# A change to a kernel

A Trainium2 kernel in Tile. Each change is traced through the code before it is run; then its result is given, and at the end why.

## The inputs

From the reference program:

~~~python
D_MODEL = 2048
BATCH = 1
SEQ = 256
DEPTH = 2
N_A_LAYERS = DEPTH // 2
N_B_LAYERS = DEPTH - N_A_LAYERS
N_META = 16
D_FF = 4 * D_MODEL
GDN_HEAD_DIM = 128
GDN_QK_HEADS = D_MODEL // 128
GDN_V_HEADS = 2 * GDN_QK_HEADS
GDN_QK_DIM = GDN_QK_HEADS * GDN_HEAD_DIM
GDN_V_DIM = GDN_V_HEADS * GDN_HEAD_DIM
GDN_CONV_DIM = 2 * GDN_QK_DIM + GDN_V_DIM
GDN_IN_DIM = GDN_CONV_DIM + GDN_V_DIM + 2 * GDN_V_HEADS
GDN_CONV_K = 4
CHUNK = 64
DIFF_HEADS = D_MODEL // 256
DIFF_QK_DIM = 128
DIFF_V_DIM = 2 * DIFF_QK_DIM
DIFF_Q_DIM = DIFF_HEADS * 2 * DIFF_QK_DIM
DIFF_KV_DIM = DIFF_Q_DIM + DIFF_HEADS * DIFF_V_DIM
ROT_DIM = DIFF_QK_DIM // 4
ROPE_THETA = 500000.0
Q_BLOCK = 128
EPS = 1e-6
kernel_name = 'yoco_gdn_diffattn_hybrid'
_drawn_inputs = setup_inputs
def setup_inputs(seed: int = 0) -> dict:
    key = jax.random.key(seed)
    ks = jax.random.split(key, 17)
    f32 = jnp.float32
    def dense(k, shape, fan_in):
        return jax.random.normal(k, shape, f32) * fan_in ** -0.5
    def gain(k, shape):
        return 1.0 + 0.05 * jax.random.normal(k, shape, f32)
    x = jax.random.normal(ks[0], (BATCH, SEQ, D_MODEL), f32)
    meta_tokens = jax.random.normal(ks[1], (N_META, D_MODEL), f32)
    norm_gains = gain(ks[2], (DEPTH, 4, D_MODEL))
    mlp_w_up = dense(ks[3], (DEPTH, D_MODEL, D_FF), D_MODEL)
    mlp_w_down = dense(ks[4], (DEPTH, D_FF, D_MODEL), D_FF)
    gdn_w_in = dense(ks[5], (N_A_LAYERS, D_MODEL, GDN_IN_DIM), D_MODEL)
    gdn_conv_w = dense(ks[6], (N_A_LAYERS, GDN_CONV_K, GDN_CONV_DIM), GDN_CONV_K)
    gdn_a_log = jnp.log(jax.random.uniform(ks[7], (N_A_LAYERS, GDN_V_HEADS), f32, 1.0, 16.0))
    dt = jnp.exp(jax.random.uniform(ks[8], (N_A_LAYERS, GDN_V_HEADS), f32,
                                    math.log(1e-3), math.log(1e-1)))
    gdn_dt_bias = dt + jnp.log(-jnp.expm1(-dt))
    gdn_o_norm = gain(ks[9], (N_A_LAYERS, GDN_HEAD_DIM))
    gdn_w_out = dense(ks[10], (N_A_LAYERS, GDN_V_DIM, D_MODEL), GDN_V_DIM)
    kv_norm = gain(ks[11], (D_MODEL,))
    w_kv = dense(ks[12], (D_MODEL, DIFF_KV_DIM), D_MODEL)
    diff_w_q = dense(ks[13], (N_B_LAYERS, D_MODEL, DIFF_Q_DIM), D_MODEL)
    diff_lambda = 0.1 * jax.random.normal(ks[14], (N_B_LAYERS, 4, DIFF_QK_DIM), f32)
    diff_subln = gain(ks[15], (N_B_LAYERS, DIFF_V_DIM))
    diff_w_o = dense(ks[16], (N_B_LAYERS, DIFF_HEADS * DIFF_V_DIM, D_MODEL), DIFF_HEADS * DIFF_V_DIM)
    return {'x': x, 'meta_tokens': meta_tokens, 'norm_gains': norm_gains,
            'mlp_w_up': mlp_w_up, 'mlp_w_down': mlp_w_down,
            'gdn_w_in': gdn_w_in, 'gdn_conv_w': gdn_conv_w, 'gdn_a_log': gdn_a_log,
            'gdn_dt_bias': gdn_dt_bias, 'gdn_o_norm': gdn_o_norm, 'gdn_w_out': gdn_w_out,
            'kv_norm': kv_norm, 'w_kv': w_kv, 'diff_w_q': diff_w_q, 'diff_lambda': diff_lambda,
            'diff_subln': diff_subln, 'diff_w_o': diff_w_o}
def setup_inputs(seed=0):
    import zlib
    import numpy as np
    out = dict(_drawn_inputs(seed))
    spreads = {}
    factors = {'diff_lambda': 14.21}
    for name, (base, spread) in spreads.items():
        noise = np.random.default_rng([zlib.crc32(name.encode()), seed]).standard_normal(out[name].shape)
        drawn = base * np.exp(spread * noise) if base else spread * noise
        out[name] = __import__('jax').numpy.asarray(drawn.astype(out[name].dtype))
    for name, factor in factors.items():
        out[name] = (out[name] * factor).astype(out[name].dtype)
    return out
~~~

## The kernel

This version passes the check below. Parts that the changes do not touch are left out, as marked.

~~~python
import heapq
import math
from contextlib import ExitStack
import concourse.bass as bass
import concourse.tile as tile
from concourse import mybir
from concourse._compat import with_exitstack
from concourse.masks import make_identity
F32 = mybir.dt.float32
F32R = mybir.dt.float32r
I32 = mybir.dt.int32
AF = mybir.ActivationFunctionType
ALU = mybir.AluOpType
AX = mybir.AxisListType
P = 128
D = 2048
KT = D // P
HD = D // 2
NM = 16
SEQ = 256
L = SEQ + NM
EPS = 1e-6
CH = [(0, 128), (128, 128), (256, 16)]
NB = 8
# ... lines 25 to 29 left out
TQ = HB * NM
# ... lines 31 to 57 left out
class Flow:
    def __init__(self):
        self.now, self.n, self.heap = 0.0, 0, []
    def add(self, gen, wait=0.0):
        self.n += 1
        heapq.heappush(self.heap, (self.now + wait, self.n, gen))
        self.tick(0.0)
    def step(self):
        due, _, gen = heapq.heappop(self.heap)
# ... lines 67 to 71 left out
    def tick(self, dt):
        end = self.now + dt
        while self.heap and self.heap[0][0] <= end:
            self.step()
        self.now = end
    def until(self, done):
        while not done():
            self.step()
@with_exitstack
def trunk(ctx: ExitStack, tc: tile.TileContext, a):
    nc = tc.nc
    const = ctx.enter_context(tc.tile_pool(name="const", bufs=1))
    wpool = ctx.enter_context(tc.tile_pool(name="wpool", bufs=3))
    accp = ctx.enter_context(tc.tile_pool(name="accp", bufs=1))
    xpool = ctx.enter_context(tc.tile_pool(name="xpool", bufs=1))
    npool = ctx.enter_context(tc.tile_pool(name="npool", bufs=2))
# ... lines 88 to 101 left out
    ring = {"held": [], "row": [], "i": 0, "pools": [wpool] * 3, "spare": []}
    flow = Flow()
    halves_of, kept = {}, []
    def halves_tile(pool, tag):
        ring[tag] = ring.get(tag, -1) + 1
# ... lines 107 to 118 left out
    def load_w(src, how=None, raw=None):
        raw = load_raw(src, raw)
        his, los = [], []
        with tc.high_priority() if how is None else ExitStack():
            for q in range(2):
                part = raw[:, q * HD:(q + 1) * HD]
# ... lines 125 to 132 left out
                upper = nc.scalar.activation(hi, part, AF.Copy)
                way = "v" if how is None else how[q]
                if way == "held":
                    if ring["square"].ins.engine == upper.ins.engine:
                        in_order(upper, ring["square"])
                    ring["held"].append((lo, part, hi))
                else:
                    eng = nc.gpsimd if way == "g" else nc.vector
                    inst = eng.tensor_tensor(lo, part, hi.bitcast(F32), ALU.subtract)
# ... lines 142 to 146 left out
    def mm3(ps, hi, lo, w0, xh, xl, nk, k0, N, part=slice(None), after=None, pair=True):
        both = halves_of[id(xh)] if pair and 2 * N <= 512 else None
        for k in range(nk)[part]:
# ... lines 150 to 152 left out
            if both is not None:
# ... lines 154 to 156 left out
                one = nc.tensor.matmul(ps[:, :2 * N].rearrange("p (t n) -> p t n", t=2), wh, both[:, :, k0 + k, :N],
# ... lines 158 to 160 left out
                ring["mm"] = one
            else:
                one = nc.tensor.matmul(ps[:, :N], wh, rh, start=(k == 0), stop=False)
                nc.tensor.matmul(ps[:, :N], wl, rh, start=False, stop=False)
                ring["mm"] = nc.tensor.matmul(ps[:, :N], wh, rl, start=False, stop=(k == nk - 1))
            if k == 0 and after is not None:
                in_order(one, after)
            flow.tick(3 * N / 2400.0)
    def whole(out, ps, N, pair=True):
# ... lines 170 to 172 left out
        return nc.scalar.copy(out, ps[:, :N])
    def in_order(inst, last):
        tc.add_manual_dep(inst.ins, last.ins.name, NOSYNC, reason="order")
    def warm(bank, n, after):
        for _ in range(n):
            inst = nc.tensor.matmul(bank[:, 512 - P:], ident, ident, start=True, stop=True)
# ... lines 179 to 188 left out
    def add_ss(ss, src, m, N, eng, bank=None):
        if m == 0:
            ss.append(npool.tile([P, L], F32, tag="ss", name="ss", bufs=1))
            return [nc.scalar.activation(ss[0][:, :N], src, AF.Square)]
# ... lines 193 to 196 left out
        if m < KT - NSQ or eng is nc.gpsimd or bank is not None:
            one = nc.scalar.activation(sq[:, :N], src, AF.Square)
        else:
            one = nc.vector.tensor_tensor(sq[:, :N], src, src, ALU.mult)
            eng = nc.vector
        if m == KT - 1:
            ss.append(sq)
            return [one]
        return [one, eng.tensor_tensor(ss[0][:, :N], ss[0][:, :N], sq[:, :N], ALU.add)]
    def squares(m, N, ss, acc, gi, after=None, bank=None):
# ... lines 207 to 209 left out
        if m < PRE[gi // 2]:
            nc.scalar.activation(acc[:, m, :N], acc[:, m, :N], AF.Copy, scale=gains[:, gi, m:m + 1])
        if after is not None and m > 0:
            tc.add_manual_dep(inst, after.ins.name, NOSYNC, reason="order")
    ALL, LATE = CH, CH[:2]
    def token_means(ss, at, pool, e=None, after=None, idle=None):
        n = len(at)
        pst = pool.tile([P, 512], F32, tag="s", name="pst")
        last = nc.tensor.matmul(pst[:, :n], ident, (eps if e is None else e)[:, :n], start=True, stop=False)
        if after is not None or "mm" in ring:
            in_order(last, ring["mm"] if after is None else after)
        for i, part in enumerate(ss):
# ... lines 222 to 228 stand in the diff
        ring["pst"] = last
        return pst[:, :n]
    def token_rstd(x):
        return rsqrt(x, "rsn", [P, x.shape[1]])
    def new_rows(pool):
        return pool.tile([P, 512], F32, tag="s", name="psr")
    def to_rows(y, at, psr, after=None):
# ... lines 236 to 242 stand in the diff
        return psr
    def rows_copy(psr):
        r = ring["p"].tile([P, L], F32, tag="rstd", name="rstd", bufs=1)
        nc.scalar.copy(r, psr[:, :L])
        return r
    def split_scaled(hi, lo, src, g):
        nc.scalar.activation(hi, src, AF.Copy, scale=g)
        nc.vector.scalar_tensor_tensor(lo, src, g, hi.bitcast(F32), ALU.mult, ALU.subtract)
    def load_const(name, shape):
# ... lines 252 to 259 left out
    xt = x0.tile([P, KT, L], F32, name="xt")
# ... lines 261 to 263 left out
    ident = const.tile([P, P], F32, name="ident")
    make_identity(nc, ident)
    inv = const.tile([P, 1], F32, name="inv")
    nc.gpsimd.memset(inv, 1.0 / D)
# ... lines 268 to 273 left out
    one = tri[:, P - 1:P]
# ... lines 275 to 278 left out
    nc.sync.dma_start(abias, a["abias"].broadcast_to([P, 2, 32]))
    xh, xl = halves_tile(xpool, "x2")
    r0 = npool.tile([P, L], F32, tag="ss", name="r0", bufs=1)
    unscaled = {}
    with tc.tile_pool(name="ps0", bufs=2, space=bass.MemoryType.PSUM) as ps0:
# ... lines 284 to 286 left out
        sq4 = [v0.tile([P, 4, L], F32, tag="sq4", name="sq4", bufs=4) for _ in quarters]
        with tc.high_priority():
            for i, q in enumerate(quarters):
                nc.scalar.activation(sq4[i], xt[:, q, :], AF.Square)
# ... lines 291 to 296 left out
        def plain(m, ks):
            for k in ks:
# ... lines 299 to 306 left out
        with tc.high_priority():
            psr = to_rows(y, ALL, new_rows(ps0))
            nc.scalar.copy(r0, psr[:, :L])
            for q in quarters:
                nc.vector.tensor_tensor(xt[:, q, :], xg[:, q, :], psr[:, None, :L].broadcast_to([P, 4, L]), ALU.mult)
                nc.scalar.copy(xh[:, q, :], xt[:, q, :])
# ... lines 313 to 316 left out
    with tc.tile_pool(name="lam", bufs=1) as lp:
        lamb = lp.tile([P, 4, P], F32, name="lamb")
        nc.sync.dma_start(lamb, a["lamb"].broadcast_to([P, 4, P]))
# ... lines 320 to 337 left out
    pss = ctx.enter_context(tc.tile_pool(name="pss", bufs=8 - PSM, space=bass.MemoryType.PSUM))
# ... lines 339 to 349 left out
    def add_normed(ss, N, gi, nxt, e=None, out=None):
        with tc.high_priority():
            at = ALL if N == L else LATE
            r1 = new_rows(pss)
            y = token_rstd(token_means(ss, at, pss, e, ring["mm"], r1))
            to_rows(y, at, r1, ring["pst"])
        groups, sums = GROUPS if out is None else GROUPS_OUT, {}
        if out is not None:
            for m in ONPE_OUT:
                sums[m] = psm.tile([P, 512], F32, tag="m", name="ps_sum")[:, :N]
                in_order(nc.tensor.matmul(sums[m], ident, hT[:, m, L - N:], start=True, stop=False), ring["psr"])
# ... lines 361 to 370 left out
        def gained(m):
            put("a", nc.scalar.activation(acc[:, m, :N], acc[:, m, :N], AF.Copy, scale=gains[:, gi, m:m + 1]))
        def scaled(m):
# ... lines 374 to 380 left out
            put("v", nc.vector.tensor_tensor(ts["tile"][:, m % 4:m % 4 + n, :N], acc[:, m:m + n, :N],
                                             r1[:, None, :N].broadcast_to([P, n, N]), ALU.mult))
        def added(m):
            key, eng = ("v", nc.vector) if m in (ONDVE if out is None else ONDVE_OUT) else ("g", nc.gpsimd)
            h = hT[:, m, t0:]
            if m in sums:
                nc.tensor.matmul(sums[m], ident, ts[m][:, :N], start=False, stop=True)
                put("a", nc.scalar.copy(h, sums[m]))
            else:
                put(key, eng.tensor_tensor(h, h, ts[m][:, :N], ALU.add))
            if nxt is not None:
# ... lines 392 to 394 left out
                else:
                    xs[m] = pss.tile([P, 512], F32, tag="s", name="x_ps")[:, :L - s0]
                    put("a", nc.scalar.activation(xs[m], hT[:, m, s0:], AF.Copy, scale=gains[:, g, m:m + 1]))
                    put("a", nc.scalar.copy(hi[:, m, :L - s0], xs[m]))
# ... lines 399 to 413 left out
        for m in range(KT + 2):
# ... lines 415 to 422 left out
            if m == HELD and ring["held"]:
                lo, part, hi = ring["held"].pop(0)
                put("v", nc.vector.tensor_tensor(lo, part, hi.bitcast(F32), ALU.subtract))
# ... lines 426 to 438 left out
        return halves_tile(xpool, "x2")
    def mlp(layer, N, xh, xl, ahead):
        at = ALL if N == L else LATE
        e = npool.tile([P, len(at)], F32, tag="eps_q2", name="eps_q2")
        NP_ = 8
        def eps_q2(ss):
            q2 = token_means(ss, at, pss)
            nc.scalar.activation(e, q2, AF.Square, scale=EPS ** 0.5)
            yield
        flow.add(stream_squares(N, eps_q2))
        yh, yl = new_y()
        def up(p):
            for i in range(8):
# ... lines 452 to 457 left out
                mm3(ps, hi, lo, 0, xh, xl, KT, 0, N, after=warm(ps, WARM[2], ring["psr"]) if p + i == 0 else None,
# ... lines 459 to 461 left out
                if pair and 2 * N <= 512:
                    nc.scalar.copy(v[:, :N], ps[:, N:2 * N])
                    nc.vector.tensor_tensor(v[:, :N], v[:, :N], ps[:, :N], ALU.add)
                    nc.vector.scalar_tensor_tensor(v[:, :N], v[:, :N], 0.0, v[:, :N], ALU.max, ALU.mult)
                    nc.scalar.copy(yh[:, q, :N], v[:, :N])
                else:
                    nc.scalar.activation(v[:, :N], ps[:, :N], AF.Relu)
                    nc.scalar.activation(yh[:, q, :N], v[:, :N], AF.Square)
# ... lines 470 to 496 left out
    wide_raw = xpool.tile([P, 2 * KT * L + EDGE], F32, tag="x2", name="wide_raw")
# ... lines 498 to 504 left out
    add_normed(ssm, L, 3, (qh, ql, 4, NM), e)
# ... lines 506 to 508 left out
    add_normed(ssm, SEQ, 5, (xh, xl, 6, NM))
# ... lines 510 to 512 left out
def gdn(ctx, tc, a, e):
# ... lines 514 to 516 left out
    psk = ctx.enter_context(tc.tile_pool(name="psk", bufs=PSK, space=bass.MemoryType.PSUM))
    ident, one, tri, gdnc, onorm, abias = (e[k] for k in ("ident", "one", "tri", "gdnc", "onorm", "abias"))
    load_w, mm3, rsqrt, xh, xl, new_acc, ssm = (e[k] for k in ("load_w", "mm3", "rsqrt", "xh", "xl", "new_acc", "ssm"))
    squares, flow, r0 = e["squares"], e["flow"], e["r0"]
    gc = ctx.enter_context(tc.tile_pool(name="gc", bufs=1))
# ... lines 522 to 526 left out
        ps = psm.tile([P, 512], F32, tag="m", name="ps_in")
        mm3(ps, hi, lo, 0, xh, xl, KT, 0, L)
        return ps
    gt = ctx.enter_context(tc.tile_pool(name="gt", bufs=2))
    LATE = CH[:2]
    gk = ctx.enter_context(tc.tile_pool(name="gk", bufs=4))
    def work(name):
        return gt.tile([P, HB, P], F32, tag="g1", name=name, bufs=G1)
    def gate_tile(name):
        return work(name).rearrange("p h i -> p (h i)")[:, :L]
    nat = gc.tile([P, 3, 64], F32, name="ba_nat")
    nc.vector.memset(nat[:, 2, :], 0.0)
    gnat, ngG, eG, neG, eGL, eLast = (
        gc.tile([P, 2, 3, 32] if i == 0 else [P, 3, 32], F32, name=name)
        for i, name in enumerate(("gnat", "ngG", "eG", "neG", "eGL", "eLast")))
# ... lines 542 to 555 stand in the diff
        nc.scalar.activation(nea, alog, AF.Exp)
        nc.vector.tensor_tensor(gn, gn, dtb, ALU.add)
        nc.vector.scalar_tensor_tensor(u, gn, -1.0, gn, ALU.mult, ALU.max)
        nc.scalar.activation(u, u, AF.Exp, scale=-1.0)
        nc.vector.tensor_scalar(bt, bt, -1.0, 87.0, ALU.mult, ALU.min)
        nc.scalar.activation(bt, bt, AF.Exp)
        nc.vector.tensor_scalar(s, u, 2.0, None, ALU.add)
        nc.vector.reciprocal(s, s)
        nc.vector.tensor_tensor(s, s, u, ALU.mult)
        nc.vector.tensor_tensor(s2, s, s, ALU.mult)
# ... lines 566 to 574 left out
        nc.sync.dma_start(b_dram, bt[:NM, 2, :])
# ... lines 576 to 579 left out
        for c, (o, n) in enumerate(CH):
            nc.tensor.matmul(pgv[:, 0, c, :], tri, gn[:, c, :], start=True, stop=True)
            nc.tensor.matmul(pgv[:, 1, c, :], one.broadcast_to([P, P]), gn[:, c, :], start=True, stop=True)
            nc.tensor.matmul(pr[:32, o:o + n], gn[:n, c, :], tri[:n, :n], start=True, stop=True)
        nc.scalar.copy(gnat, pgv)
        rows = gate_tile("g_rows")[:32]
        nc.scalar.copy(rows, pr[:32, :L])
        nc.sync.dma_start(g_dram, rows)
        by_head = lambda t: t.rearrange("i (b h) -> h i b", h=HB)
        for h in range(HB):
            nc.sync.dma_start(beta3[NM * h:NM * h + NM], by_head(b_dram)[h])
            for t in range(2):
                q = TQ * t + NM * h
                nc.sync.dma_start(G3[q:q + NM], g_dram[:, 256:L].rearrange("(b h) i -> h i b", h=HB)[h])
# ... lines 594 to 600 left out
        nc.scalar.activation(eG3, G3, AF.Exp)
        nc.vector.tensor_scalar(neG3, eG3, -1.0, None, ALU.mult)
        nc.vector.tensor_scalar(G3, G3, -1.0, None, ALU.mult)
        gated.append(True)
    G3, eG3, neG3 = (gc.tile([P, NB], F32, name=name) for name in ("G3", "eG3", "neG3"))
    beta3 = gc.tile([TQ, NB], F32, name="beta3")
    b_dram = dram.tile([NM, 32], F32, name="b_dram", bufs=1)
    g_dram = dram.tile([32, L], F32, name="g_dram", bufs=1)
    flow.add(decays(proj(96)))
    gain_h = gc.tile([P, 1], F32, name="gain_h")
# ... lines 611 to 618 stand in the diff
        ac = gt.tile([P, L], F32, tag="g272", name="cv_a", bufs=GB)
        x = ps
        if m in unscaled:
            x = gt.tile([P, L], F32, tag="g272", name="cv_x", bufs=GB)
            nc.vector.tensor_tensor(x, ps[:, :L], r0, ALU.mult)
        nc.scalar.activation(ac, x[:, :L], AF.Copy, scale=gdnc[:, m, 3:4])
        for j in (2, 1, 0):
            sh = 3 - j
            nc.vector.scalar_tensor_tensor(ac[:, sh:], x[:, :L - sh], gdnc[:, m, j:j + 1], ac[:, sh:],
                                           ALU.mult, ALU.add)
        th = ps[:, :L]
        nc.scalar.activation(th, ac, AF.Tanh, scale=0.5)
        nc.vector.scalar_tensor_tensor(out, th, 1.0, ac, ALU.add, ALU.mult)
    def forward(na, xt):
        parts, w, n = xt.shape
        tmp = gt.tile([parts, w, n], F32, tag="fw_t", name="fw_t", bufs=1)
        for i in range(1, n):
            b = na[:, None, 0:i + 1, i].broadcast_to([parts, w, i + 1])
            nc.vector.tensor_tensor(tmp[:, :, 0:i + 1], xt[:, :, 0:i + 1], b, ALU.mult)
            nc.vector.tensor_reduce(xt[:, :, i], tmp[:, :, 0:i + 1], AX.X, ALU.add)
# ... lines 639 to 645 stand in the diff
        kn = g["kn"] = gk.tile([P, 2, 2, P], F32, tag="kn", name="kn", bufs=2)
        def stats(h, t):
            yield SLACKST
            pk = psk.tile([P, 512], F32, tag="k", name="ps_kn")
            for c, (o, n) in enumerate(LATE):
                nc.tensor.transpose(pk[:n, c * P:(c + 1) * P], kq[:, h, t, o:o + n], ident)
            if t == 0:
                nc.scalar.copy(kn[:, :, h, :], pk[:, :256].rearrange("p (c d) -> p c d", d=P))
            for c, (o, n) in enumerate(LATE):
                sq = gt.tile([P, P], F32, tag="dec", name="sqk", bufs=2)
                i = 4 * (1 - t) + 2 * c + h
                nc.scalar.activation(sq[:n], pk[:n, c * P:(c + 1) * P], AF.Square, accum_out=st[:n, i:i + 1])
            if (h, t) == (1, 0):
                yield from products(b, g, st)
        for h in range(2):
            for t, m in ((1, 2 * b + h), (0, 16 + 2 * b + h)):
                ps = proj(m)
                conv_silu(ps, m, kq[:, h, t, :])
                flow.add(stats(h, t))
        return g
    def products(b, g, st):
        kq, prev = g["kq"], g["prev"]
        while not gated or prev and not prev["laid"]:
            yield 1.0
        kc = gk.tile([P, 2, HB, NM], F32, tag="kc", name="kc", bufs=1)
        for t in range(2):
            nc.scalar.copy(kc[:, t].rearrange("p (h r) i -> p h r i", r=2),
                           kq[:, :, t, 256:L][:, :, None, :].broadcast_to([P, 2, 2, NM]))
        kc = kc.rearrange("p t h i -> p (t h i)")
        yield UGAP
        pk = psk.tile([P, 512], F32, tag="k", name="ps_kn")
        nc.tensor.transpose(pk[:, :P], kc, ident)
        sq = gt.tile([P, P], F32, tag="dec", name="sqk", bufs=2)
        nc.scalar.activation(sq, pk[:, :P], AF.Square, accum_out=st[:, 8:9])
        nc.vector.tensor_scalar(st, st, 4 * EPS, None, ALU.add)
        rs = rsqrt(st, "rsg", [P, 9])
        rq = g["rq"] = gk.tile([P, 9], F32, tag="sc_rq", name="sc_rq", bufs=2)
        negc = gk.tile([P, 9], F32, tag="sc_nc", name="sc_nc", bufs=2)
        sup = g["sup"] = gk.tile([P, 2, 2, 2], F32, tag="sc_sup", name="sc_sup", bufs=2)
        nk = g["nk"] = gk.tile([P, 5], F32, tag="sc_nk", name="sc_nk", bufs=2)
        r2 = gt.tile([P, 5], F32, tag="r2", name="r2")
        nc.vector.reciprocal(r2, st[:, 4:9])
        by_pair = lambda t: t.rearrange("p (c h) -> p c h", h=2)[:, :, :, None].broadcast_to([P, 2, 2, 2])
# ... lines 689 to 691 left out
        nc.vector.scalar_tensor_tensor(negc[:TQ, 8:9], beta3[:, b:b + 1], -1.0, r2[:TQ, 4:5], ALU.mult, ALU.mult)
# ... lines 693 to 696 left out
        gb = gt.tile([P, HB, L], F32, tag="gb", name="gb", bufs=1)
        nc.sync.dma_start(gb, g_dram[None, HB * b:HB * b + HB, :].broadcast_to([P, HB, L]))
        gbm = gb[:, :, 0:256].rearrange("p h (c i) -> p h c i", i=P)
        nc.gpsimd.affine_select(gbm, gbm, pattern=[[0, HB], [0, 2], [1, P]], base=0, channel_multiplier=-1,
                                compare_op=ALU.is_ge, fill=NEG)
        gb3 = gb[:TQ, :, 256:L]
        nc.gpsimd.affine_select(gb3, gb3, pattern=[[NM, HB], [1, NM]], base=0, channel_multiplier=-1,
                                compare_op=ALU.is_ge, fill=NEG)
        nc.gpsimd.affine_select(gb3, gb3, pattern=[[-NM, HB], [0, NM]], base=0, channel_multiplier=1,
                                compare_op=ALU.is_ge, fill=NEG)
        scr = dram.tile([2, HB, 8, NM, NM], F32, name="scr")
        scr3 = dram.tile([HB, NM, NM], F32, name="scr3")
        UA = g["UA"] = []
        for c, (o, n) in enumerate(CH):
# ... lines 711 to 720 stand in the diff
                                               dec[:, None, :].broadcast_to([TQ, 2, TQ]), ALU.mult, ALU.mult)
                yield UGAP
                for h in range(HB):
                    q = slice(NM * h, NM * h + NM)
                    nc.sync.dma_start(scr3[h], ua[q, 0, q])
                break
            ua = gk.tile([P, HB, 2, P], F32, tag="UA", name="UA", bufs=3)
            UA.append(ua)
            for h in range(2):
                pu = psk.tile([P, 512], F32, tag="k", name="ps_u")
                pu_v = pu[:n, 0:2 * n].rearrange("p (t i) -> p t i", t=2)
                nc.tensor.matmul(pu_v, kq[:, h, 0, o:o + n], kq[:, h, :, o:o + n], start=True, stop=True)
                for r in range(2):
                    hv = 2 * h + r
                    dec = gt.tile([P, P], F32, tag="dec", name="dec", bufs=2)
                    nc.scalar.activation(dec[:n, :n], gb[:n, hv, o:o + n], AF.Exp,
                                         bias=ngG[:n, c, HB * b + hv:HB * b + hv + 1])
                    nc.vector.scalar_tensor_tensor(ua[:, hv], pu_v, negc[:n, 4 * c + hv:4 * c + hv + 1],
                                                   dec[:n, None, :n].broadcast_to([n, 2, n]), ALU.mult, ALU.mult)
                yield UGAP
            for bl in range(8):
                q = slice(NM * bl, NM * bl + NM)
                nc.sync.dma_start(scr[c, :, bl].rearrange("h j i -> j h i"), ua[q, :, 0, q])
            below(ua, NM)
        g["laid"] = True
        while prev and not prev["free"]:
# ... lines 747 to 749 left out
        while g["values"] < HB:
            yield 1.0
        yield from core(b, g)
    def below(ua, n):
        um = ua[:, :, 0, :].rearrange("p h (b i) -> p h b i", i=n)
        nc.gpsimd.affine_select(um, um, pattern=[[0, HB], [n, P // n], [0, n]], base=-1, channel_multiplier=-1,
                                compare_op=ALU.is_ge, fill=0.0)
    def solve(scr, scr3):
        nb = 2 * HB * 8
        na = gt.tile([nb + HB, NM, NM], F32, tag="na", name="na", bufs=1)
        xt = gt.tile([nb + HB, NM, NM], F32, tag="xt", name="xt", bufs=1)
        diag = lambda t: t.rearrange("p j i -> p (j i)")[:, 0:NM * NM:NM + 1]
# ... lines 762 to 767 left out
        scr2 = dram.tile([nb, NM, NM], F32, name="scr2")
        scr4 = dram.tile([HB, NM, NM], F32, name="scr4")
        nc.sync.dma_start(scr2, xt[:nb])
        nc.sync.dma_start(scr4, xt[nb:])
        for bl in range(8):
            q = slice(NM * bl, NM * bl + NM)
            nc.sync.dma_start(DT[q, :, :, q].rearrange("p c h j -> p (c h) j"),
                              scr2.rearrange("(x b) m j -> b m x j", b=8)[bl])
        for h in range(HB):
            q = slice(NM * h, NM * h + NM)
            nc.sync.dma_start(DT3[q, q], scr4[h])
    def values(b, g):
        nv = g["nv"] = []
        def turned(hv, vt):
            yield SLACK
            while "nk" not in g or g["prev"] and g["prev"]["chunk"] < 2:
                yield 1.0
            if not nv:
                nv.extend(gk.tile([P, HB, P], F32, tag="nv", name="nv", bufs=2) for _ in LATE)
                nv.append(gk.tile([TQ, P], F32, tag="nv3", name="nv3", bufs=2))
            pv = psk.tile([P, 512], F32, tag="k", name="ps_v")
            for c, (o, n) in enumerate(LATE):
                nc.tensor.transpose(pv[:n, c * P:(c + 1) * P], vt[:, o:o + n], ident)
            if hv == HB - 1:
                nc.tensor.transpose(pv[:TQ, 256:384], g["vc"].rearrange("p h i -> p (h i)"), ident)
                nc.scalar.activation(nv[2], pv[:TQ, 256:384], AF.Copy, scale=g["nk"][:TQ, 4:5])
            for c, (o, n) in enumerate(LATE):
                i = 2 * c + hv // 2
                nc.scalar.activation(nv[c][:n, hv], pv[:n, c * P:(c + 1) * P], AF.Copy, scale=g["nk"][:n, i:i + 1])
            g["values"] += 1
        for hv in range(HB):
            m = 32 + HB * b + hv
            ps = proj(m)
            flow.until(lambda: g["values"] >= hv - 1)
            vt = gt.tile([P, L], F32, tag="vt", name="vt", bufs=2)
            conv_silu(ps, m, vt)
            if hv == 0:
                g["vc"] = gt.tile([P, HB, NM], F32, tag="vc", name="vc", bufs=2)
            nc.scalar.copy(g["vc"][:, hv], vt[:, 256:L])
            flow.add(turned(hv, vt))
    def gates(b, g):
        oT = g["oT"] = gk.tile([P, HB, L], F32, tag="oT", name="oT", bufs=LAG + 1)
        for hv in range(HB):
            ps = proj(64 + HB * b + hv)
            t = gt.tile([P, L], F32, tag="g272", name="zt", bufs=GB)
            nc.scalar.activation(t, ps[:, :L], AF.Tanh, scale=0.5)
            nc.vector.scalar_tensor_tensor(oT[:, hv], t, 1.0, ps[:, :L], ALU.add, ALU.mult)
            g["gates"] += 1
    def core(b, g):
        kq, kn, UA, nv, rq, sup = (g[k] for k in ("kq", "kn", "UA", "nv", "rq", "sup"))
        def bank(name):
            t = psc.tile([P, 512], F32, tag="c", name=name)
            return t, t.rearrange("p (h i) -> p h i", h=HB)
        def turned(c, o, n, ov):
            while g["gates"] < HB:
                yield 1.0
# ... lines 824 to 830 stand in the diff
            t = oT[:, :, o:o + n]
            nc.vector.scalar_tensor_tensor(t, pT[:, :HB * n].rearrange("p (h i) -> p h i", h=HB), gain_h, t,
                                           ALU.mult, ALU.mult)
            if c == len(CH) - 1:
                g["done"] = True
            yield
        step = STEP7[0] if b == NB - 1 else STEP
        outs = []
        ms = gt.tile([P, 9], F32, tag="o_ms", name="o_ms")
        nc.vector.memset(ms, 1.0)
# ... lines 841 to 843 left out
        def merge(c):
            us = work("us")
            nc.gpsimd.affine_select(us.rearrange("p h (b i) -> p h b i", i=32),
                                    UA[c][:, :, 0, :].rearrange("p h (b i) -> p h b i", i=32),
                                    pattern=[[0, HB], [-32, 4], [0, 32]], base=0, channel_multiplier=1,
                                    compare_op=ALU.is_ge, fill=0.0)
            below(UA[c], 32)
# ... lines 851 to 853 left out
            _, pE = bank("ps_e")
# ... lines 855 to 857 left out
            nc.scalar.copy(ae, pE)
            yield step
            _, pD = bank("ps_d")
# ... lines 861 to 867 left out
            _, pN = bank("ps_n")
            for hv in range(HB):
                nc.tensor.matmul(pN[:, hv], dn[:, hv], UA[c][:, hv, 0, :], start=True, stop=True)
            NT = work("NT")
            nc.scalar.copy(NT, pN)
# ... lines 873 to 875 left out
        flow.add(merge(1), step)
        S = None
        for c, (o, n) in enumerate(CH):
            if c == 0:
                R = nv[0]
            elif c == 1:
                pS, pSv = bank("ps_ks")
                pQ, pQv = bank("ps_qs")
                for t, ps in enumerate((pS, pQ)):
                    for h in range(2):
                        nc.tensor.matmul(ps[:, 256 * h:256 * h + 256], kq[:, h, t, o:o + n], S[:, 2 * h:2 * h + 2, :],
                                         start=True, stop=True)
                R = work("R")
                for hv in range(HB):
                    nc.vector.scalar_tensor_tensor(R[:, hv], pSv[:, hv], neG[:, c, HB * b + hv:HB * b + hv + 1],
                                                   nv[c][:, hv], ALU.mult, ALU.add)
# ... lines 892 to 919 stand in the diff
                dt, NT = merged[c]
                def apply(x):
                    _, pa = bank("ps_a")
                    for hv in range(HB):
                        nc.tensor.matmul(pa[:, hv], NT[:, hv], x[:, hv], start=True, stop=True)
                    return pa
                if c > 0:
                    yield step
                p1 = apply(R)
                t1 = work("t1")
                nc.scalar.copy(t1, p1)
# ... lines 931 to 933 left out
                nc.vector.tensor_tensor(z, R, p2, ALU.add)
# ... lines 935 to 938 left out
                _, pw = bank("ps_w")
                for hv in range(HB):
                    nc.tensor.matmul(pw[:n, hv], dt[:, hv, :], z[:n, hv], start=True, stop=True)
                ws = work("ws")
                for hv in range(HB):
                    nc.scalar.activation(ws[:, hv], pw[:, hv], AF.Copy, scale=sup[:, c, hv // 2, hv % 2:hv % 2 + 1])
                w = work("w")
                nc.scalar.copy(w[:n], pw[:n])
# ... lines 947 to 951 left out
                S2 = gt.tile([P, HB, P], F32, tag="S", name="S")
                if c == 0:
                    nc.scalar.copy(S2, pS2v)
# ... lines 955 to 959 left out
                _, po = bank("ps_o")
                for hv in range(HB):
                    nc.tensor.matmul(po[:n, hv], UA[c][:, hv, 1, :], w[:n, hv], start=True, stop=True)
                if c == 0:
                    ov = work("ov")
                    nc.scalar.activation(ov, po, AF.Copy, scale=-1.0)
                else:
                    for hv in range(HB):
                        nc.vector.scalar_tensor_tensor(ov[:n, hv], ov[:n, hv], eG[:n, c, HB * b + hv:HB * b + hv + 1],
                                                       po[:n, hv], ALU.mult, ALU.subtract)
                for hv in range(HB):
                    nc.scalar.activation(po[:n, hv], ov[:n, hv], AF.Square, accum_out=ms[:n, HB * c + hv:HB * c + hv + 1])
            outs.append((c, o, n, ov))
            if b == NB - 1 or c == len(CH) - 1:
                cols = slice(HB * outs[0][0], min(9, HB * (c + 1)))
                mc, rqc = ms[:, cols], rq[:, cols]
                k = cols.stop - cols.start
                nc.vector.tensor_tensor(mc, mc, rqc, ALU.mult)
                nc.vector.tensor_tensor(mc, mc, rqc, ALU.mult)
                nc.vector.tensor_scalar(mc, mc, 1.0 / P, EPS, ALU.mult, ALU.add)
                ri = rsqrt(mc, "rso%d" % k, [P, k])
# ... lines 981 to 987 stand in the diff
                    flow.add(turned(cc, oo, nn, ot), STEP7[1] if b == NB - 1 else OTURN + TGAP * i)
                outs = []
            g["chunk"] = c + 1
            yield step
    def halves(g):
        while not g["done"]:
            yield 1.0
        oT = g["oT"]
        oh = gt.tile([P, HB, L], F32R, tag="oh", name="oh", bufs=1)
        ol = gt.tile([P, HB, L], F32R, tag="ol", name="ol", bufs=1)
        for hv in range(HB):
            nc.scalar.copy(oh[:, hv, :], oT[:, hv])
# ... lines 1000 to 1002 left out
    def gate_out(b, g):
        if b == 0:
            flow.add(halves(g))
        flow.until(lambda: "halves" in g)
        oh, ol = g["halves"]
        for mq in range(4):
            hi, lo = load_w(a["w_out"][b, mq])
            for j in range(4):
# ... lines 1011 to 1013 left out
                with tc.high_priority():
                    if b == 0:
                        nc.scalar.copy(acc[:, m, :], ps[:, :L])
                    else:
                        added = e["ring"]["sum"] = nc.vector.tensor_tensor(acc[:, m, :], acc[:, m, :], ps[:, :L], ALU.add)
# ... lines 1019 to 1023 left out
        if b + 1 < NB:
            flow.add(halves(gs[b + 1]))
    acc = None
    gs = []
    for b in range(NB):
        if b > 1:
            flow.until(lambda: gs[b - 2]["done"])
        gs.append(keys(b))
        if b == 1:
            gates(b, gs[b])
        values(b, gs[b])
        if b == NB - 1:
            gates(b - 1, gs[b - 1])
        if b >= NB - HOLD and b >= LAG:
            gate_out(b - LAG, gs[b - LAG])
        if b not in (1, NB - 2):
            gates(b, gs[b])
        if b == 0:
            acc = new_acc()
        if b < NB - HOLD and b >= LAG:
            gate_out(b - LAG, gs[b - LAG])
    for b in range(NB - LAG, NB):
        gate_out(b, gs[b])
    return acc
def attention(tc, a, e):
    nc = tc.nc
    npool, psm, pss, qpool = (e[k] for k in ("npool", "psm", "pss", "qpool"))
    ident, subln, nlam, new_y, wide, narrow, wstack = (
        e[k] for k in ("ident", "subln", "nlam", "new_y", "wide", "narrow", "wstack"))
    split_scaled, gains, hT, ring, row_tile = (e[k] for k in ("split_scaled", "gains", "hT", "ring", "row_tile"))
# ... lines 1054 to 1056 left out
    flow, new_x = e["flow"], e["new_x"]
    NH = 8
    W1 = NM + P
# ... lines 1060 to 1071 left out
    def project(src, xh, xl, N, ready=None, first=False, how=None, pair=True):
        hi, lo = ready or load_w(src, how)
        ps = psm.tile([P, 512], F32, tag="m", name="ps_at")
        mm3(ps, hi, lo, 0, xh, xl, KT, 0, N, after=e["warm"](ps, WARM[2], ring["psr"]) if first else None,
# ... lines 1076 to 1078 left out
    def normed(ss):
        y = token_rstd(token_means(ss, ALL + [(NM, P), (NM + P, P)], pss))
# ... lines 1081 to 1089 left out
    flow.add(e["stream_squares"](L, normed))
    qTs = []
    for m in range(KT):
        qT = row_tile("qT")[:, :SEQ]
        ps = project(a["w_q"][m], qh, ql, SEQ, e["ahead"][m] if m < LEAD else None, m == 0,
                     ("v", "v") if m < CALM else None, m >= LEAD)
        whole(qT, ps, SEQ, m >= LEAD)
        rope(qT, NM)
        qTs.append(qT)
    flow.until(lambda: not flow.heap)
    narrow(wstack)
    astack = ExitStack()
    at = astack.enter_context(tc.tile_pool(name="at", bufs=2))
    mask = at.tile([P, L], F32, name="mask", bufs=1)
    nc.gpsimd.memset(mask, 0.0)
    nc.gpsimd.affine_select(mask, mask, pattern=[[-1, L]], base=W1, channel_multiplier=1,
                            compare_op=ALU.is_ge, fill=NEG)
# ... lines 1107 to 1112 stand in the diff
            flow.add(block(h, qt, kT, vn), qt * QGAP)
    def block(h, qt, kT, vn):
        W = W1 + P * qt
        at_ = []
        for mp in range(2):
            psc = pss.tile([P, 512], F32, tag="s", name="ps_sc")
            nc.tensor.matmul(psc[:, :W], qTs[2 * h + mp][:, qt * P:(qt + 1) * P], kT[:, mp, :W], start=True, stop=True)
            sm = at.tile([P, L], F32, tag="sm", name="sm", bufs=4)
            nc.vector.tensor_tensor(sm[:, :W], psc[:, :W], mask[:, L - W:], ALU.add)
            mx = at.tile([P, 1], F32, tag="mx", name="mx")
            nc.vector.tensor_reduce(mx, sm[:, :W], AX.X, ALU.max, negate=True)
            nc.vector.tensor_tensor(mx, mx, rq[:, qt:qt + 1], ALU.mult)
            sume = at.tile([P, 1], F32, tag="sume", name="sume")
            nc.scalar.activation(sm[:, :W], sm[:, :W], AF.Exp, scale=rq[:, qt:qt + 1], bias=mx, accum_out=sume)
            rs = at.tile([P, 1], F32, tag="rs", name="rs", bufs=4)
            nc.vector.reciprocal(rs, sume)
            at_.append((sm, rs))
        (p0, r0), (p1, r1) = at_
        nc.vector.tensor_scalar(p1[:, :W], p1[:, :W], r1, nlam, ALU.mult, ALU.mult)
        nc.vector.scalar_tensor_tensor(p0[:, :W], p0[:, :W], r0, p1[:, :W], ALU.mult, ALU.add)
        yield ASTEP[0]
        pa = pss.tile([P, 512], F32, tag="s", name="ps_at_t")
# ... lines 1135 to 1148 stand in the diff
        ms = at.tile([P, 2], F32, tag="ms", name="ms")
        nc.scalar.activation(junk, ov, AF.Square, accum_out=ms[:, 0:1])
        nc.vector.tensor_scalar(ms[:, 0:1], ms[:, 0:1], 1.0 / 256, EPS, ALU.mult, ALU.add)
        ri = rsqrt(ms[:, 0:1], "rsa", [P, 1])
        nc.vector.tensor_scalar(ov, ov, ri, None, ALU.mult)
        yield ASTEP[2]
        pT = pss.tile([P, 512], F32, tag="s", name="ps_ot")
        for half in range(2):
            nc.tensor.transpose(pT[:, half * P:(half + 1) * P], ov[:, half * P:(half + 1) * P], ident)
        for half in range(2):
            m = 2 * h + half
            q = slice(half * P, (half + 1) * P)
            t = slice(qt * P, (qt + 1) * P)
            g = subs[:, half:half + 1]
# ... lines 1163 to 1170 stand in the diff
        q = slice(half * P, (half + 1) * P)
        nc.scalar.copy(vn[:, 0:2, q], pv[:, 0:256].rearrange("p (c d) -> p c d", d=P))
        nc.scalar.copy(vn[:NM, 2, q], pv[:NM, 256:384])
    for h in range(NH):
        kT = at.tile([P, 2, L], F32, tag="kT", name="kT")
        for mp in range(2):
# ... lines 1177 to 1189 stand in the diff
        ring["spare"] += [(t[:, 2 * i * HD:(2 * i + 1) * HD], t[:, (2 * i + 1) * HD:(2 * i + 2) * HD]) for i in range(2)]
    ssm = []
    def product(m, part=slice(None), opened=None):
        hi, lo, ps = opened or (*load_w(a["w_o"][m]), psm.tile([P, 512], F32, tag="m", name="ps_wo"))
        mm3(ps, hi, lo, 0, oh, ol, KT, 0, SEQ, part, pair=m < KT - 1)
        return hi, lo, ps
    def finish(m, opened):
        ps = opened[-1]
        ring["sum"] = whole(acc[:, m, :SEQ], ps, SEQ, m < KT - 1)
        squares(m, SEQ, ssm, acc, 5)
    early = [product(m, slice(0, KT - 2)) for m in range(EARLY)]
    flow.until(lambda: not flow.heap)
# ... lines 1202 to 1218 left out
def layout(inputs):
# ... lines 1220 to 1225 left out
    inv = np.float32(500000.0) ** (-np.arange(0, 32, 2, dtype=np.float32) / np.float32(32))
    ang = inv[:, None] * pos[None, :]
    c, s = np.cos(ang), np.sin(ang)
    return {
# ... lines 1230 to 1238 left out
        "eye16": np.repeat(np.eye(16, dtype=np.float32).reshape(4, 1, 4, 16), 4, axis=1).reshape(NM, 4, NM),
# ... lines 1240 to 1263 left out
~~~

## The check

Each version is built for the chip and then run in the instruction-level simulator with its race detector on. The run must end, and the outputs must be finite and agree with the reference within bounds. A version can fail by a data race, a semaphore race, a deadlock, NaN or inf, wrong values, a read of memory that it has not written, or a refusal by the build. The simulator fills memory that was never written with NaN and refuses most reads of bytes that still belong to an earlier tile. Tile gives a tile its slot at its first write; tiles of one tag take their slots in the order in which the code first writes them, while other ready work may be reordered; a deadlock over slots is found when the kernel is built.

## Change 1, to the kernel above

~~~diff
--- before.py
+++ after.py
@@ -222,7 +222,7 @@
             if after is not None and i == len(ss) - 1:
                 last = warm(idle, WARM[0], last)
             for c, (o, w) in reversed(list(enumerate(at))):
-                one = nc.tensor.matmul(pst[:w, c:c + 1], part[:, o:o + w], inv, start=False,
+                one = nc.tensor.matmul(pst[:, c:c + 1], part[:, o + w - P:o + w], inv, start=False,
                                        stop=(i == len(ss) - 1 and c == 0))
                 in_order(one, last)
                 last = one
@@ -236,7 +236,7 @@
         if after is not None:
             after = warm(psr, WARM[1], after)
         for c, (o, w) in enumerate(at):
-            ring["psr"] = one = nc.tensor.matmul(psr[:, o:o + w], y[:w, c:c + 1].broadcast_to([w, P]), ident[:w, :w],
+            ring["psr"] = one = nc.tensor.matmul(psr[:, o:o + w], y[:, c:c + 1].broadcast_to([P, P]), ident[:, P - w:],
                                                  start=True, stop=True)
             if after is not None:
                 in_order(one, after)
@@ -542,14 +542,14 @@
     beta = nat[:, :, 0:32]
     gated = []
     def decays(ps):
-        ba = gate_tile("ba")[:64]
-        nc.vector.tensor_tensor(ba, ps[:64, :L], r0[:64], ALU.mult)
+        ba = gate_tile("ba")
+        nc.vector.tensor_tensor(ba, ps[:, :L], r0, ALU.mult)
         yield GATES[0]
         pt = psk.tile([P, 512], F32, tag="k", name="ps_ba")
         for c, (o, n) in enumerate(CH):
-            nc.tensor.transpose(pt[:n, 64 * c:64 * c + 64], ba[:, o:o + n], ident[:64, :64])
-        nc.scalar.copy(nat[:, 0:2, :], pt[:, 0:128].rearrange("p (c h) -> p c h", h=64))
-        nc.scalar.copy(nat[:NM, 2, :], pt[:NM, 128:192])
+            nc.tensor.transpose(pt[:n, P * c:P * c + P], ba[:, o:o + n], ident)
+        nc.scalar.copy(nat[:, 0:2, :], pt[:, 0:2 * P].rearrange("p (c h) -> p c h", h=P)[:, :, 0:64])
+        nc.scalar.copy(nat[:NM, 2, :], pt[:NM, 2 * P:2 * P + 64])
         bt, gn = nat[:, :, 0:32], nat[:, :, 32:64]
         dtb, alog = (abias[:, None, i, :].broadcast_to([P, 3, 32]) for i in range(2))
         u, s, s2, nea = (work(name)[:, 0:3, 0:32] for name in ("sp_u", "sp_s", "sp_s2", "nea"))
@@ -611,8 +611,10 @@
     nc.vector.tensor_scalar(gain_h, onorm, 0.5, None, ALU.mult)
     DT = gc.tile([P, 2, HB, P], F32, name="DT")
     nc.vector.memset(DT, 0.0)
-    DT3 = gc.tile([TQ, TQ], F32, name="DT3")
-    nc.vector.memset(DT3, 0.0)
+    DT3, R3, ov3 = (gc.tile([P, P], F32, name=name) for name in ("DT3", "R3", "ov3"))
+    UA3s = [gc.tile([P, 2, TQ], F32, name="UA3%d" % i) for i in range(2)]
+    for t in (DT3, R3, ov3, *UA3s):
+        nc.vector.memset(t, 0.0)
     KQ3 = gc.tile([P, 2, 2 * TQ + TQ - NM], F32, name="KQ3")
     nc.vector.memset(KQ3, 0.0)
     def conv_silu(ps, m, out):
@@ -639,7 +641,7 @@
     def heads(t, b):
         return t[:, :, HB * b:HB * b + HB].rearrange("p c (h r) -> p c h r", r=2)
     def keys(b):
-        g = {"done": False, "free": False, "laid": False, "gates": 0, "values": 0, "chunk": 0,
+        g = {"done": False, "free": False, "laid": False, "third": False, "gates": 0, "values": 0, "chunk": 0,
              "prev": gs[-1] if gs else None}
         st = gt.tile([P, 9], F32, tag="st", name="st")
         kq = g["kq"] = gk.tile([P, 2, 2, L], F32, tag="kq", name="kq", bufs=2)
@@ -711,10 +713,12 @@
             while prev and prev["chunk"] < min(c, 1):
                 yield 1.0
             if c == 2:
-                ua = gk.tile([TQ, 2, TQ], F32, tag="UA3", name="UA3", bufs=2)
+                assert b < 2 or gs[b - 2]["third"]
+                ua = UA3s[b % 2]
                 UA.append(ua)
+                ua = ua[:TQ]
                 pu = psk.tile([P, 512], F32, tag="k", name="ps_u")
-                nc.tensor.matmul(pu[:TQ, :P], kc[:, :TQ], kc, start=True, stop=True)
+                nc.tensor.matmul(pu[:, :P], kc, kc, start=True, stop=True)
                 dec = gt.tile([P, P], F32, tag="dec", name="dec", bufs=2)[:TQ, :TQ]
                 nc.scalar.activation(dec.rearrange("p (h i) -> p h i", i=NM), gb3, AF.Exp, bias=G3[:TQ, b:b + 1])
                 nc.vector.scalar_tensor_tensor(ua, pu[:TQ, :P].rearrange("p (t i) -> p t i", t=2), negc[:TQ, 8:9],
@@ -824,7 +828,8 @@
             oT = g["oT"]
             pT = psc.tile([P, 512], F32, tag="c", name="ps_ot")
             if c == 2:
-                nc.tensor.transpose(pT[:, :TQ], ov[TQ:, 0, :], ident[TQ:, TQ:])
+                nc.tensor.transpose(pT[:, :P], ov, ident)
+                pT = pT[:, TQ:]
             else:
                 for hv in range(HB):
                     nc.tensor.transpose(pT[:, hv * n:(hv + 1) * n], ov[:n, hv], ident[:n, :n])
@@ -892,28 +897,29 @@
                 ov = work("ov")
                 nc.scalar.copy(ov, pQv)
             else:
+                while g["prev"] and not g["prev"]["done"]:
+                    yield 1.0
                 nc.scalar.copy(KQ3[:, :, TQ - NM:].rearrange("p h (t x) -> p h t x", t=2)[:, :, :, 0:n], kq[:, :, :, o:o + n])
                 pS, _ = bank("ps_ks")
                 for hv in range(HB):
                     w0 = TQ - NM - NM * hv
                     nc.tensor.matmul(pS[:, :P], KQ3[:, hv // 2, w0:w0 + P], S[:, hv, :], start=(hv == 0), stop=(hv == HB - 1))
-                few = lambda name: gt.tile([P, 1, P], F32, tag="g3", name=name, bufs=3)
-                R = few("R3")
-                nc.vector.scalar_tensor_tensor(R[:TQ, 0], pS[:TQ, :P], neG3[:TQ, b:b + 1], nv[2], ALU.mult, ALU.add)
-                ov = few("ov3")
-                nc.scalar.copy(ov[TQ:, 0], pS[TQ:, :P])
+                R, ov = R3, ov3
+                nc.vector.scalar_tensor_tensor(R[:TQ], pS[:TQ, :P], neG3[:TQ, b:b + 1], nv[2], ALU.mult, ALU.add)
+                nc.scalar.copy(ov[TQ:], pS[TQ:, :P])
                 yield step
                 pw, _ = bank("ps_w")
-                nc.tensor.matmul(pw[:TQ, :P], DT3, R[:TQ, 0], start=True, stop=True)
+                nc.tensor.matmul(pw[:, :P], DT3, R, start=True, stop=True)
                 g["free"] = True
-                w = few("w3")
-                nc.scalar.copy(w[:TQ, 0], pw[:TQ, :P])
+                w = gt.tile([P, P], F32, tag="g3", name="w3", bufs=1)
+                nc.scalar.copy(w, pw[:, :P])
                 yield step
                 po, _ = bank("ps_o")
-                nc.tensor.matmul(po[:, :P], UA[2].rearrange("p t i -> p (t i)"), w[:TQ, 0], start=True, stop=True)
-                nc.vector.scalar_tensor_tensor(ov[TQ:, 0], ov[TQ:, 0], eG3[TQ:, b:b + 1], po[TQ:, :P],
+                nc.tensor.matmul(po[:, :P], UA[2].rearrange("p t i -> p (t i)"), w, start=True, stop=True)
+                g["third"] = True
+                nc.vector.scalar_tensor_tensor(ov[TQ:], ov[TQ:], eG3[TQ:, b:b + 1], po[TQ:, :P],
                                                ALU.mult, ALU.subtract)
-                nc.scalar.activation(po[TQ:, :P], ov[TQ:, 0], AF.Square, accum_out=ms[TQ:, 8:9])
+                nc.scalar.activation(po[TQ:, :P], ov[TQ:], AF.Square, accum_out=ms[TQ:, 8:9])
             if c < 2:
                 while c not in merged:
                     yield 1.0
@@ -981,7 +987,7 @@
                 nc.vector.tensor_tensor(ri, ri, rqc, ALU.mult)
                 for i, (cc, oo, nn, ot) in enumerate(outs):
                     if cc == 2:
-                        nc.scalar.activation(ot[TQ:, 0], ot[TQ:, 0], AF.Copy, scale=ri[TQ:, k - 1:k])
+                        nc.scalar.activation(ot[TQ:], ot[TQ:], AF.Copy, scale=ri[TQ:, k - 1:k])
                     else:
                         for hv in range(HB):
                             nc.scalar.activation(ot[:, hv], ot[:, hv], AF.Copy, scale=ri[:, HB * i + hv:HB * i + hv + 1])
@@ -1107,6 +1113,11 @@
     subs = at.tile([P, 2], F32, name="subs", bufs=1)
     nc.vector.tensor_scalar(subs, subln, 1.0 - LAMBDA_INIT, None, ALU.mult)
     oh, ol = new_y()
+    aTs = [at.tile([P, 3, P], F32, name="aT%d" % i, bufs=1) for i in range(2)]
+    vns = [at.tile([P, 3, 256], F32, name="vn%d" % i, bufs=1) for i in range(2)]
+    for t in (*aTs, *vns):
+        nc.gpsimd.memset(t[:, 2, :], 0.0)
+    used = [0] * NH
     def head(h, kT, vn):
         yield SLACK
         for qt in range(2):
@@ -1135,14 +1146,17 @@
         ks = [(0, 128), (128, 16)] if qt == 0 else CH
         for i, (o, n) in enumerate(ks):
             nc.tensor.transpose(pa[:n, i * P:(i + 1) * P], p0[:, o:o + n], ident)
-        aT = at.tile([P, 3, P], F32, tag="aT", name="aT")
+        assert h == 0 or used[h - 1] > qt
+        aT = aTs[qt]
         nf = len(ks) - 1
         nc.scalar.copy(aT[:, 0:nf, :], pa[:, 0:nf * P].rearrange("p (c d) -> p c d", d=P))
-        nc.scalar.copy(aT[:NM, nf, :], pa[:NM, nf * P:(nf + 1) * P])
+        nc.scalar.copy(aT[:NM, 2, :], pa[:NM, nf * P:(nf + 1) * P])
         yield ASTEP[1]
         po = pss.tile([P, 512], F32, tag="s", name="ps_o")
         for i, (o, n) in enumerate(ks):
-            nc.tensor.matmul(po[:, 0:256], aT[:n, i, :], vn[:n, o // P, :], start=(i == 0), stop=(i == len(ks) - 1))
+            nc.tensor.matmul(po[:, 0:256], aT[:, i if n == P else 2, :], vn[:, o // P, :], start=(i == 0),
+                             stop=(i == len(ks) - 1))
+        used[h] += 1
         ov = at.tile([P, 256], F32, tag="ov", name="ov")
         nc.scalar.copy(ov, po[:, :256])
         junk = at.tile([P, 256], F32, tag="junk", name="junk", bufs=1)
@@ -1163,8 +1177,9 @@
             nc.scalar.activation(oh[:, m, t], pT[:, q], AF.Copy, scale=g)
             nc.vector.scalar_tensor_tensor(ol[:, m, t], pT[:, q], g, oh[:, m, t].bitcast(F32),
                                            ALU.mult, ALU.subtract)
-    def turned(vt, vn, half):
+    def turned(h, vt, vn, half):
         yield SLACK
+        assert h < 2 or used[h - 2] == 2
         pv = pss.tile([P, 512], F32, tag="s", name="ps_v")
         for c, (o, n) in enumerate(CH):
             nc.tensor.transpose(pv[:n, c * P:(c + 1) * P], vt[:, o:o + n], ident)
@@ -1177,13 +1192,13 @@
             ps = project(a["w_kv"][2 * h + mp], xh, xl, L)
             nc.scalar.copy(kT[:, mp, :], ps[:, :L])
             rope(kT[:, mp, :], 0)
-        vn = at.tile([P, 3, 256], F32, tag="vn", name="vn")
+        vn = vns[h % 2]
         flow.add(head(h, kT, vn))
         for half in range(2):
             ps = project(a["w_kv"][16 + 2 * h + half], xh, xl, L)
             vt = at.tile([P, L], F32, tag="vt", name="vt")
             nc.scalar.copy(vt, ps[:, :L])
-            flow.add(turned(vt, vn, half))
+            flow.add(turned(h, vt, vn, half))
     ring["spare"] = [None] * RING
     for t in new_x():
         t = t.rearrange("p k l -> p (k l)")
~~~

### Trace

1. Hunks in order.
- `token_means`: each mean column now covers 128 rows of `pst`, with `part[:, o + w - P:o + w]` as stationary operand.
- `to_rows`: K becomes 128, with `ident[:, P - w:]` as moving operand.
- `decays`: `ba` gets 128 partitions and `pt` a stride of 128 columns.
- `gc`: `DT3` grows; `R3`, `ov3` and two `UA3s` are new, zeroed and persistent.
- `keys`: flag `third`. `products`: `UA3s[b % 2]`, an assert, and `pu` over 128 rows.
- Core `turned`: one full transpose, then `pT[:, TQ:]`.
- Core chunk 2: a wait on the previous `done`, persistent `R3`/`ov3`, and tag `g3` with one buffer.
- Scale line: 2-D index. Attention: `aTs`, `vns`, `used`, two asserts, full-K matmuls, `turned(h, ...)`.

2. Does the mean column still match its tokens? For c=0 the slice is 0:128 and for c=1 it is 128:256. For c=2, 256+16-128 = 144, so it is 144:272, and token 256+j lands in row 112+j. The smallest start is 0 and the end is L=272, in range. The extra entries (16,128) and (144,128) have w=P and are unchanged. With `LATE`, N=256 and the slices end at 256. The opening matmul `pst[:, :n]` with `start=True` covers all rows, so every added write accumulates on epsilon.

3. Does `to_rows` undo that shift? `out[m, j] = sum_k y[k,2] * ident[k, 112+j] = y[112+j, 2]`, which is token 256+j. Rows 0..111 of that column are true means of tokens 144..255 plus epsilon, so their rsqrt is finite and its product with zero is zero. For w=128 the slice is `ident[:, 0:]`. In `mlp`, `e` is filled from `token_means` in the same shifted rows and is added through `ident` in the same rows, so the two agree. Lines 1081 to 1089, which use `y` in attention, are left out.

4. `decays`: are rows 64..127 of `ps` written? `decays` gets `proj(96)`, which is `unscaled[96]`; `plain` writes its `[:, :L]` over all partitions. `r0` is written by `nc.scalar.copy(r0, psr[:, :L])` over all partitions. `gate_tile` gives 512 columns cut to 272. Transposes go to columns 0:128, 128:256 and 256:384, inside one bank. `pt[:, 0:256]` viewed as (2,128) and cut to 64 gives [P,2,64], matching `nat[:, 0:2, :]`; `256:320` matches `nat[:NM, 2, :]`. The padding in the weights for tile 96 comes from left-out layout lines; its values reach only unread columns.

5. Do the nameless-tag tiles share one slot? `gc` has bufs=1 and the new tiles carry only `name=`. The passing `gnat, ngG, eG, ...` generator does just that with six tiles live together, so each name yields its own slot. Bytes per partition: old 256 + 1024 + 1536 = 2816, new 512*3 + 1024 + 512 = 3072. Growth is 256 bytes; the total cannot be formed. In attention, two `aT` of 1536 and two `vn` of 3072 replace two buffers each, so nothing grows.

6. Chunk 2 arithmetic. `R[:TQ]` is written and rows 64..127 hold the memset zeros. `DT3` receives only `DT3[q, q]` with q below 64, so `pw` rows 64..127 are 0 and the full copy into `w` reads written PSUM. `UA[2]` is the whole [P,2,64] tile with only `ua[:TQ]` written after its memset, so its lower rows are zero. `po[:, :P]` equals the old product. Scalar and vector operands at `TQ:` start at partition 64 on both sides, as shapes [64,128] and [64,1].

7. Transposing `ov3`: input rows 0..63 are zeros and rows 64..127 are data, so `pT[:, 64:128]` holds the wanted columns. `pT[:, :HB*n]` after the reslice is exactly 64 wide. The c<2 path keeps `pT` unsliced.

8. Can a persistent tile be overwritten in traced order before its last reader? `R3`, `ov3` and `KQ3` of b are written after `g["prev"]["done"]`, and `done` is set after the previous chunk-2 transpose. `w3` with one buffer is covered by the same wait. For `UA3s`, the main loop runs `flow.until(lambda: gs[b - 2]["done"])` before `keys(b)`; `done` follows `third`, so the assert holds for b=2, 4 and 7. Tile then orders the traced WAR pairs.

9. Can the new wait spin for ever? It needs `done` of b-1, which needs `gates` of b-1. Block 0: gates(0) ran at b=0. Block 6 waits on done(5), and gates(5) ran at b=5. Block 7 waits on done(6), but gates(6) runs only after `values(7)`. `values(7)` needs `nk` of 7, and for its turns `chunk` of 6 at least 2; chunk 2 is reached before the chunk-2 wait. `free` of 6 needs done(5), already forced. So values(7) ends, gates(6) runs, and core(7) proceeds. A `gate_out` placed before gates(7) needs blocks up to 7-LAG, none of which waits on block 7.

10. Does the later chunk 2 cause slot starvation? While waiting, core(b) holds its `S` and two `ov` of tag `g1`. The previous `turned` writes only `psc` and `oT`, asking for no `g1` tile. The wait comes before `bank("ps_ks")`, so no PSUM slot is held. core(b+1) starts only after `free` of b.

11. Attention operands. qt=0: `ks` = (0,128),(128,16), nf=1; slots 0 and 2 are written and the second matmul pairs `aT[:, 2]` with `vn[:, 1]`. Rows 16..127 of `aT` slot 2 stay zero, while `vn[:, 1]` is fully written by the `vn[:, 0:2, q]` copy. qt=1: slots 0, 1, 2 against `vn` 0, 1, 2, with both slot-2 tails zeroed. Slot 2 is written only at `:NM`.

12. Do the asserts hold? Each k-projection ticks 16*3*272/2400 = 5.4, so heads are about 22 apart. `used[h-1] > qt` needs the earlier head's same block past `ASTEP[1]`, a fixed delay shorter than the period unless it exceeds 22. `used[h-2] == 2` has more than two periods. The constants are left out.

13. Weighing. No printed line gives a wrong value, an unwritten read or a cycle. The riskiest new access is the shared `ov3`/`R3`, closed by `while g["prev"] and not g["prev"]["done"]`. What remains is the 256 bytes of growth, the hidden step constants behind the asserts, and slot order under the shifted schedule. The forecast is a pass.

Verdict before the run: it passes the check (chance of passing: 84 in 100).

### Result

The version passed the check. It also gave the right result on a Trainium2 chip.

## Why change 1 passed

A near version deadlocked:

~~~text
DeadlockException: Deadlock detected!
Tile wide_raw_12417 (needed by I-12428, InstDMACopy from kernel.py::117) is waiting for a slot of tag 'x2' of pool 'xpool' (bufs=1); all of that tag's slots are held by x2_112.
Tile UA3_269 (needed by I-274, InstMemset from kernel.py::617) is waiting for a slot of tag 'UA3' (without tag= or offset=, a tile's tag is its name) of pool 'gc' (bufs=1); all of that tag's slots are held by UA3_268.
Tile xt_3423 (needed by I-3424, InstMemset from kernel.py::766) is waiting for a slot of tag 'xt' (without tag= or offset=, a tile's tag is its name) of pool 'gt' (bufs=1); all of that tag's slots are held by xt_2329.
[cut]
~~~

From that version to this one:

~~~diff
--- before.py
+++ after.py
@@ -613,5 +613,5 @@
     nc.vector.memset(DT, 0.0)
     DT3, R3, ov3 = (gc.tile([P, P], F32, name=name) for name in ("DT3", "R3", "ov3"))
-    UA3s = [gc.tile([P, 2, TQ], F32, name="UA3") for _ in range(2)]
+    UA3s = [gc.tile([P, 2, TQ], F32, name="UA3%d" % i) for i in range(2)]
     for t in (DT3, R3, ov3, *UA3s):
         nc.vector.memset(t, 0.0)
@@ -1114,6 +1114,6 @@
     nc.vector.tensor_scalar(subs, subln, 1.0 - LAMBDA_INIT, None, ALU.mult)
     oh, ol = new_y()
-    aTs = [at.tile([P, 3, P], F32, name="aT", bufs=1) for _ in range(2)]
-    vns = [at.tile([P, 3, 256], F32, name="vn", bufs=1) for _ in range(2)]
+    aTs = [at.tile([P, 3, P], F32, name="aT%d" % i, bufs=1) for i in range(2)]
+    vns = [at.tile([P, 3, 256], F32, name="vn%d" % i, bufs=1) for i in range(2)]
     for t in (*aTs, *vns):
         nc.gpsimd.memset(t[:, 2, :], 0.0)
~~~

The easiest place to break was turning rotating tiles into persistent ones: where a tag has one buffer, two tiles that live together need two tags. `name="UA3%d" % i` gives each `UA3s` tile its own tag in `gc`. `"aT%d" % i` and `"vn%d" % i` do the same in attention.

The near version had `name="UA3"` twice. Its message states the rule: without `tag=` or `offset=`, a tile's tag is its name. `UA3_269`, needed by the memset I-274, waits for the only slot, which `UA3_268` holds. That tile is read in blocks 0, 2, 4 and 6. Block 2's writes of the shared `R3` and `ov3` follow block 1's reads, and block 1 multiplies by `UA[2]`, which is `UA3_269`. `w3` has one buffer, so block 2's multiply by `UA3_268` waits for block 1's multiply, and the slot can never be freed first. The `wide_raw` and `xt` lines are likely consequences. The twin `aT` and `vn` names likely held the same fault; the printed part of the message does not show it.

Reuse across blocks is kept in order by `while g["prev"] and not g["prev"]["done"]` and by the main loop's wait on `gs[b - 2]["done"]`. The values hold because the memset rows contribute zeros, and `ident[:, P - w:]` undoes the row shift.

The trace in hindsight. The forecast was right. Step 5 decided it: it asked whether the `gc` tiles share a slot and closed this with the six differently named tiles. It never tested the names of the `aT` and `vn` tiles, only their bytes.

Recounted: 2816 and 3072 bytes, growth 256; 5.44 per projection and 21.76 per head; slice 144:272.

Step 12 rested on left-out delays and partly on the old rotation; the completed build settles its asserts. Step 4 rested on left-out layout lines for tile 96, and step 3 left the use of `y` in attention open; the correct outputs settle both for these inputs. The result also settles the space and slot-order doubts of step 13.

To carry over. When rotating tiles are replaced by several persistent tiles made in a comprehension with one buffer for each tag, check that each gets a distinct name or tag, since the name is the tag by default. Then check that the last reader of each shared tile is traced before its next writer.
